# A change to a kernel

A Trainium2 kernel in Tile for eight cores. Each change is traced through the code before it is run; then its result is given, and at the end why.

## The inputs

From the reference program:

~~~python
D_MODEL = 1024
BATCH = 1
SEQ = 1024
DEPTH = 1
N_MEM = 256
EPS = 1e-6
MLSTM_HEADS = 4
MLSTM_HEAD_DIM = D_MODEL // 4
MLSTM_WIDTH = MLSTM_HEADS * MLSTM_HEAD_DIM
QKV_BLOCK = 4
CONV_WIDTH = 4
CHUNK = 64
ATTN_HEADS = 8
ATTN_HEAD_DIM = D_MODEL // 16
ATTN_WIDTH = ATTN_HEADS * ATTN_HEAD_DIM
ROPE_DIM = ATTN_HEAD_DIM // 4
ROPE_THETA = 500000.0
DILATED_PATTERNS = ((128, 1), (512, 4), (2048, 16))
BAND_BLOCK = 128
XATTN_HEADS = 4
XATTN_HEAD_DIM = D_MODEL // 8
XATTN_WIDTH = XATTN_HEADS * XATTN_HEAD_DIM
MIX_WIDTH = MLSTM_WIDTH + ATTN_WIDTH + XATTN_WIDTH
IN_SIZES = [MLSTM_WIDTH] * 3 + [ATTN_WIDTH] * 4 + [XATTN_WIDTH] * 2
IN_WIDTH = sum(IN_SIZES)
IN_OFFSETS = [int(o) for o in np.cumsum(IN_SIZES)[:-1]]
kernel_name = "hymba_mlstm_dilated_memory_block"
_first_inputs = setup_float32
_narrow_inputs = setup_float32
~~~

The reference program's inputs, by name, type and shape, before any split over the cores:

~~~text
x: bfloat16 [1, 1024, 1024]
mem: bfloat16 [1, 256, 1024]
g_norm: bfloat16 [1, 1024]
w_in: bfloat16 [1, 1024, 6144]
conv_w: bfloat16 [1, 4, 1024]
conv_b: bfloat16 [1, 1024]
w_q_blk: bfloat16 [1, 256, 4, 4]
w_k_blk: bfloat16 [1, 256, 4, 4]
w_v_blk: bfloat16 [1, 256, 4, 4]
w_gate: bfloat16 [1, 3072, 8]
b_gate: bfloat16 [1, 8]
g_head: bfloat16 [1, 1024]
skip: bfloat16 [1, 1024]
g_mem: bfloat16 [1, 1024]
w_mem_kv: bfloat16 [1, 1024, 1024]
w_out: bfloat16 [1, 2048, 1024]
g_final: bfloat16 [1024]
~~~

## The kernel

This version passes the check below. Parts that the changes do not touch are left out, as marked.

~~~python
import math
import numpy as np
import concourse.bass as bass
from concourse import mybir
from concourse.replica_groups import get_cc_xor_peer_info
F32 = mybir.dt.float32
BF16 = mybir.dt.bfloat16
ACT = mybir.ActivationFunctionType
ALU = mybir.AluOpType
AX = mybir.AxisListType
S = 1024
D = 1024
EPS = 1e-6
NEG = -30000.0
def input_shard_spec():
    head = ("core_a", "core_b")
    return {
        "conv_w": (None, None, head),
        "conv_b": (None, head),
        "w_q_blk": (None, head, None, None),
        "w_k_blk": (None, head, None, None),
        "w_v_blk": (None, head, None, None),
        "g_head": (None, head),
        "skip": (None, head),
    }
def _tables():
# ... lines 27 to 42 left out
    rope = np.stack([np.tile(cs, (2, 1)), np.tile(sn, (2, 1))], axis=1)
# ... lines 44 to 69 left out
def kernel(tc, ins, outs):
# ... lines 71 to 91 left out
    POOL = [mybir.EngineType.Pool]
    def route(arm, rank):
        p = get_cc_xor_peer_info(arm.logical, (arm.logical % 8) ^ rank)
        return dict(pid=p.peer_pid, routing_id=p.peer_routing_id, dma_engine_mask=p.peer_dma_mask)
    def arrivals(arm, rank):
        x_ = (arm.logical % 8) ^ rank
        return bin(get_cc_xor_peer_info(arm.logical ^ x_, x_).peer_dma_mask).count("1")
    from contextlib import ExitStack
    with ExitStack() as es:
        cpool = es.enter_context(tc.tile_pool(name="consts", bufs=1))
        big = es.enter_context(tc.tile_pool(name="big", bufs=1))
        wk = es.enter_context(tc.tile_pool(name="work", bufs=2))
        sm = es.enter_context(tc.tile_pool(name="small", bufs=4))
        ps = es.enter_context(tc.tile_pool(name="ps", bufs=4, space=bass.MemoryType.PSUM))
        ps2 = es.enter_context(tc.tile_pool(name="ps2", bufs=2, space=bass.MemoryType.PSUM))
        def after(dma, first):
            tc.add_manual_dep(
                dma.ins, first.ins.name,
                mybir.DependencyInfo(mybir.DependencyClass.Sync, mybir.DependencyReason.DATA),
                reason="bulk loads behind the exchange",
            )
        cb = cpool.tile([128, 292], BF16, name="cb")
        nc.sync.dma_start(out=cb[:], in_=cb_d[:, :])
        cf = cpool.tile([128, 512], F32, name="cf")
        nc.sync.dma_start(out=cf[:], in_=cf_d[:, :])
        vec = cpool.tile([32, 128], BF16, name="vec")
        nc.gpsimd.dma_start(out=vec[0:8, :], in_=ins["g_norm"][0].rearrange("(a b) -> a b", b=128))
        nc.gpsimd.dma_start(out=vec[8:16, :], in_=ins["g_mem"][0].rearrange("(a b) -> a b", b=128))
        nc.gpsimd.dma_start(out=vec[16:24, :], in_=ins["conv_w"][0].rearrange("w (t b) -> (w t) b", b=128))
        nc.gpsimd.dma_start(out=vec[24:26, :], in_=ins["conv_b"][0].rearrange("(t b) -> t b", b=128))
        nc.gpsimd.dma_start(out=vec[26:28, :], in_=ins["g_head"][0].rearrange("(t b) -> t b", b=128))
        nc.gpsimd.dma_start(out=vec[28:30, :], in_=ins["skip"][0].rearrange("(t b) -> t b", b=128))
        blkw = cpool.tile([128, 2, 3, 4], BF16, name="blkw")
        for i, nm in enumerate(("w_q_blk", "w_k_blk", "w_v_blk")):
# ... lines 126 to 128 left out
        for g in range(2):
            t = big.tile([128, 4, D], BF16, name=f"xrow{g}")
            xt += [t[:, j, :] for j in range(4)]
        def xload(lb):
            hh = h if lb < 4 else ho
            nc.sync.dma_start(out=xt[lb], in_=x[bass.ds(hh * 128 + 256 * (lb % 4), 128), :])
        for lb in range(4):
            xload(lb)
        xh = big.tile([16, D], BF16, name="xh")
# ... lines 138 to 140 left out
        def wload(name, offs, eng):
            t = big.tile([128, 8, sum(n for _, n in offs)], BF16, name=name)
            o = 0
            dmas = []
            for src, n in offs:
                dmas.append(
                    eng.dma_start(out=t[:, :, o : o + n], in_=w_in[:, bass.ds(src, n)].rearrange("(k p) c -> p k c", p=128))
                )
                o += n
            return t, dmas
        w_xm, _ = wload("w_xm", [(m * 256, 256)], nc.sync)
        hs_ = cpool.tile([128, 2], F32, name="hs_")
        nc.sync.dma_start(out=hs_[:], in_=hs_d[bass.ds(h, 1), :, :].rearrange("o p c -> p (o c)"))
        eh = cpool.tile([8, 512], F32, name="eh")
        nc.sync.dma_start(out=eh[:], in_=eh_d[bass.ds(h, 1), :, :].rearrange("o p c -> p (o c)"))
        wgt = cpool.tile([128, 3, 2, 8], BF16, name="wgt")
# ... lines 157 to 165 left out
        rope = cpool.tile([128, 2, S], BF16, name="rope")
        nc.sync.dma_start(out=rope[:], in_=rope_d[bass.ds(h, 1), :, :, :].rearrange("o p b c -> p (o b) c"))
        bgb = cpool.tile([128, 2], BF16, name="bgb")
        nc.sync.dma_start(out=bgb[:, 0:1], in_=ins["b_gate"][0][bass.ds(m, 1)].partition_broadcast(128))
        nc.sync.dma_start(out=bgb[:, 1:2], in_=ins["b_gate"][0][bass.ds(m + 4, 1)].partition_broadcast(128))
        amask = cpool.tile([128, S], F32, name="amask")
        nc.sync.dma_start(out=amask[:], in_=amask_d[:, :])
        def late_loads(first):
            dmas = []
            w_x, d = wload("w_x", [(5120 + m * 128, 128), (5632 + m * 128, 128)], nc.sync)
            dmas += d
            memt = big.tile([128, 2, D], BF16, name="memt")
            dmas.append(nc.sync.dma_start(out=memt[:], in_=mem.rearrange("(b p) d -> p b d", p=128)))
            w_kvt = big.tile([128, 8, 256], BF16, name="w_kvt")
            for i in range(2):
                dmas.append(
                    nc.sync.dma_start(
                        out=w_kvt[:, :, 128 * i : 128 * i + 128],
                        in_=w_kv[:, bass.ds(m * 128 + 512 * i, 128)].rearrange("(k p) c -> p k c", p=128),
                    )
                )
            w_o = {}
            for i in (3, 2, 0, 1):
                w_o[i] = big.tile([128, 4, D], BF16, name=f"w_o{i}", **({"tag": f"xrow{i}"} if i < 2 else {}))
# ... lines 190 to 197 left out
            xres = big.tile([128, D], BF16, name="xres")
            dmas.append(nc.sync.dma_start(out=xres[:], in_=x[bass.ds(pid * 128, 128), :]))
            gfin = cpool.tile([128, D], BF16, name="gfin")
            dmas.append(nc.sync.dma_start(out=gfin[:], in_=ins["g_final"][:].partition_broadcast(128)))
            for i, d in enumerate(dmas):
                after(d, first if i < 2 else dmas[i - 2])
            return w_x, memt, w_kvt, w_o, xres, gfin
        ident = cb[:, 0:128]
        perm = cb[:, 128:256]
# ... lines 207 to 211 left out
        mhalf = cpool.tile([128, 8], F32, name="mhalf")
        nc.vector.memset(mhalf[:], -0.5)
        onecol = cpool.tile([128, 8], F32, name="onecol")
        nc.vector.memset(onecol[:], 1.0)
        zcol = cpool.tile([8, 1], F32, name="zcol")
        nc.vector.memset(zcol[:], 0.0)
        pre = cpool.tile([128, 9], F32, name="pre")
        nc.vector.memset(pre[:, 0:1], 0.0)
        carry = cpool.tile([1, 9], F32, name="carry")
        nc.vector.memset(carry[:, 0:1], 0.0)
        def fold_g(wt, n, g, eng):
            for k in range(8):
                eng.tensor_scalar(wt[:, k, 0:n], wt[:, k, 0:n], g[:, k : k + 1], 1.0, ALU.mult, ALU.mult)
        def weave(main, fill):
            owed = 0.0
            for w in main:
                owed += w
                while owed > 0:
                    try:
                        owed -= next(fill)
                    except StopIteration:
                        break
        late = []
        def flush():
            while late:
                late.pop(0)()
        def chain(*gens):
            for g in gens:
                yield from g
        def drain(g):
            for _ in g:
                pass
        def mix(a, b, share):
            owed = 0.0
            for c in a:
                yield c
                owed += c * share + 0.05
                while owed > 0:
                    try:
                        d = next(b)
                    except StopIteration:
                        break
                    owed -= d
                    yield d
            yield from b
        ORDERED = {mybir.EngineType.PE, mybir.EngineType.Activation, mybir.EngineType.DVE}
        es.enter_context(tc.manual_schedule(engines=ORDERED))
        def small_weights():
            for t in range(2):
                pb = ps.tile([128, 3, 128], BF16, tag="mm", name="pb")
# ... lines 262 to 265 left out
            pa = ps.tile([128, 512], F32, tag="mm", name="pa")
# ... lines 267 to 272 left out
            yield 0.5
            nc.scalar.activation(AQ[:].rearrange("p t c -> p (t c)"), pa[:, 0:256], ACT.Copy, scale=0.25 / 16.0)
            for t in range(2):
                for kind in range(2):
# ... lines 277 to 280 left out
        AQ = cpool.tile([128, 2, 128], BF16, name="AQ")
        WG = cpool.tile([128, 2, 2, 16], BF16, name="WG")
        class Rows:
            def __init__(self, src, n, dst):
                self.src, self.n, self.dst = src, n, dst
            def square(self, on_act):
                n = self.n
                self.ss = sm.tile([128, 1], F32, tag="ss", name="ss", bufs=10)
                if on_act:
                    junk = wk.tile([128, D], BF16, tag="P", name="junk")
                    nc.scalar.activation(junk[0:n, :], self.src, ACT.Square, accum_out=self.ss[0:n, :])
                else:
                    junk = wk.tile([128, D], BF16, tag="hs", name="junk", bufs=1)
                    nc.vector.tensor_tensor_reduce(
                        junk[0:n, :], self.src, self.src, 1.0, 0.0, ALU.mult, ALU.add, self.ss[0:n, :]
                    )
            def mean(self):
                n = self.n
                ms = sm.tile([128, 1], F32, tag="ms", name="ms", bufs=10)
                nc.vector.tensor_scalar(ms[0:n, :], self.ss[0:n, :], 1.0 / D, EPS, ALU.mult, ALU.add)
                self.rs = sm.tile([128, 1], F32, tag="rs", name="rs", bufs=10)
                nc.gpsimd.tensor_tensor(self.rs[0:n, :], ms[0:n, :], mhalf[0:n, 0:1], ALU.pow)
            def scale(self):
                n = self.n
                self.xn = wk.tile([128, D], BF16, tag="PT", name="xn", bufs=3)
                nc.vector.tensor_scalar(self.xn[0:n, :], self.src, self.rs[0:n, :], None, ALU.mult)
            def transpose(self):
                n = self.n
                self.pt = ps.tile([128, 8, 128], BF16, tag="mm", name="pt")
                for k in range(8):
                    nc.tensor.transpose(self.pt[:, k, 0:n], self.xn[0:n, 128 * k : 128 * k + 128], ident[0:n, 0:n])
            def store(self, on_act):
                src = self.pt[:, :, 0 : self.n]
                if len(self.dst.shape) == 4:
                    src = src.rearrange("p k (j c) -> p k j c", j=4)
                if on_act:
                    nc.scalar.copy(self.dst, src)
                else:
                    nc.vector.tensor_copy(self.dst, src)
        xT = big.tile([128, 8, 4 * 132 + 512], BF16, name="xT")
# ... lines 321 to 330 left out
        own[1].mean()
        own[0].scale()
        own[0].transpose()
        own[3].square(False)
        own[1].scale()
        own[1].transpose()
        own[2].mean()
        own[3].mean()
        halo.mean()
        own[0].store(True)
        own[2].scale()
        own[2].transpose()
        own[1].store(False)
        halo.scale()
        halo.transpose()
        own[3].scale()
        pv = ps.tile([128, 32], BF16, tag="mm", name="pv")
        nc.tensor.transpose(pv[:, 0:30], vec[0:30, :], ident[0:30, 0:30])
        vv = cpool.tile([128, 32], F32, name="vv")
        nc.vector.tensor_copy(vv[:, 0:30], pv[:, 0:30])
        gn = vv[:, 0:8]
        gm = vv[:, 8:16]
        hb = cpool.tile([128, 2], F32, name="hb")
        gsk = cpool.tile([128, 4], F32, name="gsk")
        nc.vector.tensor_scalar(hb[:], vv[:, 24:26], 0.5, None, ALU.mult)
        nc.vector.tensor_scalar(gsk[:, 0:2], vv[:, 26:28], 0.5, None, ALU.mult)
        nc.vector.tensor_scalar(gsk[:, 2:4], vv[:, 28:30], 0.25, None, ALU.mult)
        fold_g(w_xm, 256, gn, nc.vector)
        halo.store(False)
        own[2].store(True)
# ... lines 361 to 366 left out
        BD = cpool.tile([128, 2, 3, 128], BF16, name="BD")
        BDT = cpool.tile([128, 2, 3, 128], BF16, name="BDT")
        for t in range(2):
            for i in range(3):
                nc.gpsimd.tensor_tensor(
                    BD[:, t, i, :].rearrange("p (n d) -> p n d", d=4),
                    blkw[:, t, i, :].unsqueeze(1).broadcast_to([128, 32, 4]),
# ... lines 374 to 376 left out
        dg = cpool.tile([128, 2, 4, 128], BF16, name="dg")
        for t in range(2):
            for w in range(4):
                nc.gpsimd.tensor_scalar(dg[:, t, w, :], ident, vv[:, 16 + 2 * w + t : 17 + 2 * w + t], 1.0, ALU.mult, ALU.mult)
        smallw = small_weights()
        xm = big.tile([128, 2, 4, 132], BF16, name="xm")
        kvo = big.tile([128, 1024 + 1028], BF16, name="kvo")
        kvr = big.tile([128, 1024 + 1028], BF16, name="kvr")
# ... lines 385 to 389 left out
        for t in range(2):
            for hf in range(2):
                p = ps.tile([128, 2, 132], F32, tag="mm", name="p")
# ... lines 393 to 403 left out
        for t in range(2):
            p = ps.tile([128, 512], F32, tag="mm", name="p")
# ... lines 406 to 410 left out
            u = wk.tile([128, 512], BF16, tag="u", name="u")
            nc.scalar.activation(u[:], p[:], ACT.Tanh, bias=hb[:, t : t + 1], scale=0.5)
            u1 = wk.tile([128, 512], BF16, tag="u1", name="u1")
            nc.vector.tensor_scalar(u1[:], u[:], 1.0, None, ALU.add)
            nc.vector.scalar_tensor_tensor(xco[:, t, :], p[:], vv[:, 24 + t : 25 + t], u1[:], ALU.add, ALU.mult)
            oth[t].scale()
        for g in range(2):
            p = ps.tile([128, 2, 256], F32, tag="mm", name="p")
            for b in range(2):
                for t in range(2):
                    nc.tensor.matmul(
                        p[:, b, 128 * t : 128 * t + 128], xm[:, t, 2 * g + b, 4:132], BD[:, t, 2, :], start=True, stop=True
                    )
            nc.scalar.activation(vmo[:, 2 * g : 2 * g + 2, 0:256], p[:], ACT.Copy, scale=0.5)
        gsend = cpool.tile([16, 512], BF16, name="gsend")
        p = ps.tile([128, 512], F32, tag="mm", name="p")
# ... lines 427 to 437 left out
        grecv = cpool.tile([16, 512], BF16, name="grecv")
# ... lines 439 to 442 left out
        with tc.collective(replica_groups=groups, shared_outs=[kvr[:]], sems=1, stream="p") as cc:
            for arm in tc.SwitchCoreId(POOL, n=128):
                mate = (arm.logical % 8) ^ 1
                cc.remote_dma(kvr[:], kvo[:], remote_sem=cc.sems[0], **route(arm, mate))
                cc.wait_inc(cc.sems[0], arrivals(arm, mate), acquire=[kvr[:]])
        w_x, memt, w_kvt, w_o, xres, gfin = late_loads(gcopy)
        fold_g(w_at, 256, gn, nc.gpsimd)
        fold_g(w_zo, 512, gn, nc.gpsimd)
        qm = big.tile([128, 2, 512], BF16, name="qm")
        def f_q():
            for t in range(2):
                p = ps.tile([128, 512], F32, tag="mm", name="p")
                nc.tensor.matmul(p[:], AQ[:, t, :], xco[:, t, :], start=True, stop=True)
                nc.scalar.copy(qm[:, t, :], p[:])
                yield 0.25
        def f_oth():
            oth[2].scale()
            for j in (1, 2, 3):
                oth[j].transpose()
                if j == 1:
                    oth[3].scale()
                yield 0.5
                oth[j].store(False)
        qk = big.tile([128, S], BF16, name="qk")
        kT = big.tile([64, S], BF16, name="kT")
        va = big.tile([128, 8, 64], BF16, name="va")
        sza = big.tile([128, 8, 64], BF16, name="sza")
        def cols(o, k):
            return xo[:, k, :, 4:132] if o == 0 else xr[:, k, :].rearrange("p (j c) -> p j c", j=4)
        def glob(ap, hh):
            if len(ap.shape) == 2:
                ap = ap.rearrange("p (j b c) -> p j b c", b=2, c=128)
            else:
                ap = ap.rearrange("p (j b) c -> p j b c", b=2)
            return ap[:, :, bass.ds(hh, 1), :].rearrange("p j b c -> p (j b) c")
        qr = [None, None]
        def f_qk(o):
            p = ps.tile([128, 4, 128], F32, tag="mm", name="p")
            for k in range(8):
                nc.tensor.matmul(p[:], w_at[:, k, 0:128], cols(o, k), start=(k == 0), stop=(k == 7))
                if k in (1, 3, 5):
                    yield 0.5
            qr[o] = wk.tile([128, 4, 128], BF16, tag="qr", name="qr")
            nc.scalar.copy(qr[o][:], p[:])
            yield 0.5
        def f_rope():
            for o in range(2):
                sl = slice(512 * o, 512 * o + 512)
                p2 = ps.tile([128, 4, 128], F32, tag="mm", name="p2")
                nc.tensor.matmul(
                    p2[:].rearrange("p j c -> p (j c)"), perm, qr[o][:].rearrange("p j c -> p (j c)"), start=True, stop=True
                )
                t2 = wk.tile([128, 4, 128], BF16, tag="t2", name="t2")
                nc.gpsimd.tensor_tensor(t2[:], qr[o][:], rope[:, 0, sl].rearrange("p (j c) -> p j c", j=4), ALU.mult)
                t1 = wk.tile([128, 4, 128], BF16, tag="t1", name="t1")
                nc.vector.tensor_tensor(t1[:], p2[:], rope[:, 1, sl].rearrange("p (j c) -> p j c", j=4), ALU.mult)
                nc.gpsimd.tensor_tensor(glob(qk[:], h if o == 0 else ho), t1[:], t2[:], ALU.add)
                yield 0.25
            nc.vector.tensor_copy(kT[:], qk[64:128, :])
        def f_v(o):
            for hh in (h if o == 0 else ho,):
                p = ps.tile([128, 4, 128], F32, tag="mm", name="p")
                for b in range(4):
                    for k in range(8):
                        nc.tensor.matmul(
                            p[:, b, :], cols(o, k)[:, b, :], w_at[:, k, 128:256], start=(k == 0), stop=(k == 7)
                        )
                    if b < 3:
                        yield 0.5
                nc.scalar.activation(glob(va[:], hh), p[:, :, 0:64], ACT.Copy, scale=0.5)
                u = wk.tile([128, 4, 64], BF16, tag="u", name="u")
                nc.scalar.activation(u[:], p[:, :, 64:128], ACT.Tanh, scale=0.5)
                flush()
                late.append(
                    lambda hh=hh, u=u, p=p: nc.vector.scalar_tensor_tensor(
                        glob(sza[:], hh), u[:], 1.0, p[:, :, 64:128], ALU.add, ALU.mult
                    )
                )
                yield 0.5
        zm = big.tile([128, 2, 512], BF16, name="zm")
        om = big.tile([128, 4, 256], BF16, name="om")
        sgz = big.tile([128, 2, 2, 512], BF16, name="sgz", tag="w_xm")
        skz = sgz[:, 0, :, :]
        gz = sgz[:, 1, :, :]
        def f_z():
            for t in range(2):
                p = ps.tile([128, 512], F32, tag="mm", name="p")
                for k in range(8):
                    nc.tensor.matmul(
                        p[:].rearrange("p (j c) -> p j c", j=4), w_zo[:, k, 128 * t : 128 * t + 128], cols(0, k),
                        start=(k == 0), stop=(k == 7),
                    )
                    if k == 3:
                        yield 1.0
                nc.gpsimd.tensor_scalar(skz[:, t, :], xco[:, t, :], gsk[:, 2 + t : 3 + t], 1.0, ALU.mult, ALU.mult)
                u = wk.tile([128, 512], BF16, tag="u", name="u")
                nc.scalar.activation(u[:], p[:], ACT.Tanh, scale=0.5)
                flush()
                def silu_z(t=t, u=u, p=p):
                    nc.vector.scalar_tensor_tensor(zm[:, t, :], u[:], 1.0, p[:], ALU.add, ALU.mult)
                    nc.gpsimd.tensor_tensor(skz[:, t, :], skz[:, t, :], zm[:, t, :], ALU.mult)
                    nc.gpsimd.tensor_scalar(gz[:, t, :], zm[:, t, :], gsk[:, t : t + 1], 1.0, ALU.mult, ALU.mult)
                late.append(silu_z)
                yield 1.0
        def f_om():
            for g in range(2):
                p = ps.tile([128, 2, 256], F32, tag="mm", name="p")
                for b in range(2):
                    j = 2 * g + b
                    for k in range(8):
                        nc.tensor.matmul(
                            p[:, b, :], xo[:, k, j, 4:132], w_zo[:, k, 256:512], start=(k == 0), stop=(k == 7)
                        )
                    if b == 0:
                        yield 1.0
                omg = om[:, 2 * g : 2 * g + 2, :]
                nc.scalar.activation(omg, p[:], ACT.Tanh, scale=0.5)
                nc.gpsimd.tensor_scalar(omg, omg, 1.0, 1.0, ALU.add, ALU.mult)
                flush()
                yield 1.0
        al = cpool.tile([128, 3, 4], F32, name="al")
        bb = big.tile([128, 512], F32, name="bb")
        bm = big.tile([128, 4, 128], F32, name="bm")
        em = cpool.tile([128, 4], F32, name="em")
        def g_chain():
            pg = ps.tile([128, 4, 2, 2], F32, tag="mm", name="pg")
# ... lines 569 to 575 left out
            bg = sm.tile([128, 2], F32, tag="bg", name="bg")
            nc.vector.tensor_copy(bg[:], bgb[:])
            fg = sm.tile([128, 8], F32, tag="fg", name="fg")
            nc.vector.tensor_scalar(fg[:], pgv[:, :, 1], bg[:, 1:2], None, ALU.add)
            af = sm.tile([128, 8], F32, tag="af", name="af")
            nc.vector.scalar_tensor_tensor(af[:], fg[:], -1.0, fg[:], ALU.mult, ALU.min)
            ef = sm.tile([128, 8], F32, tag="ef", name="ef")
            nc.scalar.activation(ef[:], af[:], ACT.Exp)
            lnf = sm.tile([128, 8], F32, tag="lnf", name="lnf")
            nc.scalar.activation(lnf[:], ef[:], ACT.Ln, bias=1.0)
            nc.scalar.preload_act_table_set("exp_and_others")
            li = sm.tile([128, 8], F32, tag="li", name="li")
            nc.vector.tensor_scalar(li[:], pgv[:, :, 0], bg[:, 0:1], None, ALU.add)
            lf = sm.tile([128, 8], F32, tag="lf", name="lf")
            nc.vector.scalar_tensor_tensor(lf[:], fg[:], 0.0, lnf[:], ALU.min, ALU.subtract)
            nc.vector.tensor_tensor_scan(pre[:, 1:9], onecol[:], lf[:], 0.0, ALU.mult, ALU.add)
            yield 1.8
            pF = ps.tile([128, 8], F32, tag="mm", name="pF")
            nc.tensor.matmul(pF[:], trif, lf[:], start=True, stop=False)
            nc.tensor.matmul(pF[:], onesf, pre[:, 0:8], start=False, stop=True)
            at = sm.tile([128, 8], F32, tag="at", name="at")
            nc.vector.tensor_tensor(at[:], li[:], pF[:], ALU.subtract)
            Ft = sm.tile([128, 8], F32, tag="Ft", name="Ft")
            nc.vector.tensor_copy(Ft[:], pF[:])
            yield 0.8
            pr = ps.tile([8, 128], F32, tag="mm", name="pr")
            nc.tensor.transpose(pr[:], at[:], identf)
            loc = sm.tile([8, 128], F32, tag="loc", name="loc", bufs=1)
            nc.vector.tensor_tensor_scan(loc[:], zcol[:].broadcast_to([8, 128]), pr[:], 0.0, ALU.max, ALU.max)
            atv = at[:].rearrange("p (j b) -> p j b", b=2)
            nc.vector.tensor_copy(al[:, 0, :], atv[:, :, bass.ds(h, 1)].rearrange("p j b -> p (j b)"))
            nc.vector.tensor_copy(al[:, 1, :], atv[:, :, bass.ds(ho, 1)].rearrange("p j b -> p (j b)"))
            yield 0.9
            pl = ps.tile([1, 8], F32, tag="mm", name="pl")
            nc.tensor.matmul(pl[:], loc[:, 127:128], identf[0:8, 0:8], start=True, stop=True)
            nc.vector.tensor_tensor_scan(carry[:, 1:9], zcol[0:1, :].broadcast_to([1, 8]), pl[:], 0.0, ALU.max, ALU.max)
            nc.vector.tensor_scalar(al[:, 2, :], al[:, 1, :], hs_[:, 1:2], None, ALU.add)
            yield 0.7
            pcol = ps.tile([8, 1], F32, tag="mm", name="pcol")
            nc.tensor.matmul(pcol[:], carry[0:1, 0:8], onesf[0:1, 0:1], start=True, stop=True)
            cmx = sm.tile([8, 128], F32, tag="cmx", name="cmx", bufs=1)
            nc.vector.tensor_tensor(cmx[:], loc[:], pcol[:].broadcast_to([8, 128]), ALU.max)
            yield 0.7
            pb_ = ps.tile([128, 512], F32, tag="mm", name="pb_")
            for j in range(4):
                cs = slice(128 * j, 128 * j + 128)
                nc.tensor.matmul(pb_[:, cs], eh[:, cs], cmx[:], start=True, stop=True)
            pm = ps.tile([128, 8], F32, tag="mm", name="pm")
            nc.tensor.transpose(pm[:], cmx[:], identf[0:8, 0:8])
            nc.scalar.copy(bb[:], pb_[:])
            nc.vector.tensor_tensor(
                bm[:], pb_[:].rearrange("p (j c) -> p j c", j=4), trim.unsqueeze(1).broadcast_to([128, 4, 128]), ALU.add
            )
            mo = sm.tile([128, 8], F32, tag="mo", name="mo")
            nc.vector.tensor_tensor(mo[:], pm[:], Ft[:], ALU.add)
            nc.scalar.activation(
                em[:], mo[:].rearrange("p (j b) -> p j b", b=2)[:, :, bass.ds(h, 1)].rearrange("p j b -> p (j b)"),
                ACT.Exp, scale=-1.0,
            )
            yield 1.2
        WT = big.tile([128, 2, 4, 512], BF16, name="WT")
        def w_chain():
            pend = None
            for o in range(2):
                xk = xco if o == 0 else xcr
                for i in range(4):
                    c0 = 128 * i
                    E_ = wk.tile([128, 512], BF16, tag="E", name="E_", bufs=3)
                    if o == 0:
                        nc.scalar.activation(E_[:, c0 : c0 + 128], bm[:, i, :], ACT.Exp, bias=al[:, 0, i : i + 1])
                    else:
                        nc.scalar.activation(E_[:, c0 : c0 + 128], bb[:, c0 : c0 + 128], ACT.Exp, bias=al[:, 2, i : i + 1])
                    if i < 3:
                        nc.scalar.activation(
                            E_[:, c0 + 128 : 512], bb[:, c0 + 128 : 512], ACT.Exp, bias=al[:, o, i : i + 1]
                        )
                    p = ps.tile([128, 512], F32, tag="mm", name="p")
                    for t in range(2):
                        nc.tensor.matmul(
                            p[:, c0:512], xk[:, t, c0 : c0 + 128], qm[:, t, c0:512], start=(t == 0), stop=(t == 1)
                        )
                    nc.vector.tensor_tensor(WT[:, o, i, c0:512], p[:, c0:512], E_[:, c0:512], ALU.mult)
                    yield 0.5
        yTj = big.tile([128, 4, 2, 128], BF16, name="yTj")
        def h_chain():
            pv4 = ps2.tile([128, 4, 256], F32, tag="big", name="pv4")
            pden = ps.tile([128, 4], F32, tag="mm", name="pden")
            for j in range(4):
                n = 0
                for o in range(2):
                    vk = vmo if o == 0 else vmr
                    for i in range(j + 1):
                        lhs = WT[:, o, i, 128 * j : 128 * j + 128]
                        nc.tensor.matmul(pv4[:, j, :], lhs, vk[:, i, 0:256], start=(n == 0), stop=(n == 2 * j + 1))
                        n += 1
            for j in range(4):
                n = 0
                for o in range(2):
                    vk = vmo if o == 0 else vmr
                    for i in range(j + 1):
                        lhs = WT[:, o, i, 128 * j : 128 * j + 128]
                        nc.tensor.matmul(pden[:, j : j + 1], lhs, vk[:, i, 256:257], start=(n == 0), stop=(n == 2 * j + 1))
                        n += 1
            h0 = wk.tile([128, 4, 256], F32, tag="hs", name="h0", bufs=1)
            hsum = sm.tile([128, 4], F32, tag="hsum", name="hsum")
            for j in range(4):
                nc.vector.tensor_tensor_reduce(
                    h0[:, j, :], pv4[:, j, :], om[:, j, :], 1.0, 0.0, ALU.mult, ALU.add, hsum[:, j : j + 1]
                )
            nm = sm.tile([128, 4], F32, tag="nm", name="nm")
            nc.vector.tensor_scalar(nm[:], hsum[:], -1.0 / 256.0, None, ALU.mult)
            dm = sm.tile([128, 4], F32, tag="dm", name="dm")
            nc.vector.scalar_tensor_tensor(dm[:], pden[:], -1.0, em[:], ALU.mult, ALU.max)
            nc.vector.tensor_tensor(dm[:], pden[:], dm[:], ALU.max)
            rd = sm.tile([128, 4], F32, tag="rd", name="rd")
            nc.vector.reciprocal(rd[:], dm[:])
            yield 0.5
            ssq = sm.tile([128, 4], F32, tag="ssq", name="ssq")
            for j in range(4):
                junk = wk.tile([128, 256], BF16, tag="o1", name="junk")
                nc.scalar.activation(junk[:], h0[:, j, :], ACT.Square, bias=nm[:, j : j + 1], accum_out=ssq[:, j : j + 1])
                yield 0.5
            ve = sm.tile([128, 4], F32, tag="ve", name="ve")
            nc.vector.scalar_tensor_tensor(ve[:], ssq[:], 1.0 / 256.0, rd[:], ALU.mult, ALU.mult)
            nc.vector.tensor_tensor(ve[:], ve[:], rd[:], ALU.mult)
            nc.vector.tensor_scalar(ve[:], ve[:], EPS, None, ALU.add)
            rv = sm.tile([128, 4], F32, tag="rv", name="rv")
            nc.gpsimd.tensor_tensor(rv[:], ve[:], mhalf[:, 0:4], ALU.pow)
            nc.gpsimd.tensor_tensor(rv[:], rv[:], rd[:], ALU.mult)
            nmr = sm.tile([128, 4], F32, tag="nmr", name="nmr")
            nc.gpsimd.tensor_tensor(nmr[:], rv[:], nm[:], ALU.mult)
            hn = wk.tile([128, 4, 256], BF16, tag="hn", name="hn", bufs=1)
            for j in range(4):
                nc.gpsimd.tensor_scalar(hn[:, j, :], h0[:, j, :], rv[:, j : j + 1], nmr[:, j : j + 1], ALU.mult, ALU.add)
            yield 3.5
            for jj in range(2):
                pt = ps.tile([128, 2, 2, 128], BF16, tag="mm", name="pt")
                for j2 in range(2):
                    for t in range(2):
                        nc.tensor.transpose(pt[:, j2, t, :], hn[:, 2 * jj + j2, 128 * t : 128 * t + 128], ident)
                cs = slice(256 * jj, 256 * jj + 256)
                yT = wk.tile([128, 2, 2, 128], BF16, tag="yT", name="yT")
                nc.vector.tensor_tensor(yT[:], pt[:], gz[:, :, cs].rearrange("p t (j c) -> p j t c", j=2), ALU.mult)
                nc.gpsimd.tensor_tensor(
                    yTj[:, 2 * jj : 2 * jj + 2, :, :], yT[:], skz[:, :, cs].rearrange("p t (j c) -> p j t c", j=2), ALU.add
                )
                yield 1.0
        ya = big.tile([128, 8, 64], BF16, name="ya")
        att = {}
        def a_scores(qb):
            L = 128 * (qb + 1)
            pS = ps2.tile([128, S], F32, tag="big", name="pS")
            for c0 in range(0, L, 512):
                n = min(512, L - c0)
                nc.tensor.matmul(
                    pS[:, c0 : c0 + n], qk[0:64, 128 * qb : 128 * qb + 128], kT[:, c0 : c0 + n], start=True, stop=True
                )
            sm_t = wk.tile([128, S], F32, tag="sm_t", name="sm_t")
            mxa = sm.tile([128, 1], F32, tag="mxa", name="mxa")
            nc.vector.tensor_tensor_reduce(
                sm_t[:, 0:L], pS[:, 0:L], amask[:, S - L : S], -0.125, 3.0e38, ALU.add, ALU.min, mxa[:]
            )
            la = sm.tile([128, 1], F32, tag="la", name="la")
            P = wk.tile([128, S], BF16, tag="P", name="P")
            nc.scalar.activation(P[:, 0:L], sm_t[:, 0:L], ACT.Exp, bias=mxa[:], scale=-1.0, accum_out=la[:])
            att[qb] = [P, la]
        def a_transpose(qb):
            P, la = att[qb]
            rla = sm.tile([128, 1], F32, tag="rla", name="rla")
            nc.vector.reciprocal(rla[:], la[:])
            pt = ps.tile([128, 8, 128], BF16, tag="mm", name="pt")
            for b in range(qb + 1):
                nc.tensor.transpose(pt[:, b, :], P[:, 128 * b : 128 * b + 128], ident)
            PT = wk.tile([128, 8, 128], BF16, tag="PT", name="PT", bufs=3)
            nc.scalar.copy(PT[:, 0 : qb + 1, :], pt[:, 0 : qb + 1, :])
            att[qb] = [PT, rla]
        def a_out(qb):
            PT, rla = att[qb]
            po = ps.tile([128, 64], F32, tag="mm", name="po")
            for b in range(qb + 1):
                nc.tensor.matmul(po[:], PT[:, b, :], va[:, b, :], start=(b == 0), stop=(b == qb))
            nc.vector.scalar_tensor_tensor(ya[:, qb, :], po[:], rla[:], sza[:, qb, :], ALU.mult, ALU.mult)
        def f_att():
            for i in range(10):
                if i < 8:
                    a_scores(i)
                    yield 0.07 * (i + 1)
                if 1 <= i < 9:
                    a_transpose(i - 1)
                    yield 0.07 * i
                if i >= 2:
                    a_out(i - 2)
                    yield 0.04 * (i - 1)
        mT = big.tile([128, 8, 256], BF16, name="mT")
        kx = big.tile([128, 256], BF16, name="kx")
        vx = big.tile([128, 2, 128], BF16, name="vx")
        qx = big.tile([128, 512], BF16, name="qx")
        szx = big.tile([128, 512], BF16, name="szx")
        yx = big.tile([128, 512], BF16, name="yx")
        px = big.tile([128, 4, 256], BF16, name="px")
        pxT = big.tile([128, 2, 512], BF16, name="pxT")
        memrows = [Rows(memt[:, b, :], 128, mT[:, :, 128 * b : 128 * b + 128]) for b in range(2)]
        def mem_norm():
            for r in memrows:
                r.square(True)
            for r in memrows:
                r.mean()
        def f_x1():
            mem_norm()
            fold_g(w_kvt, 256, gm, nc.vector)
            yield 0.0
            for r in memrows:
                r.scale()
            for r in memrows:
                r.transpose()
                r.store(False)
                yield 0.5
            p = ps.tile([128, 512], F32, tag="mm", name="p")
            for k in range(8):
                nc.tensor.matmul(p[:, 0:256], w_kvt[:, k, 0:128], mT[:, k, :], start=(k == 0), stop=(k == 7))
                if k == 3:
                    yield 0.5
            nc.scalar.copy(kx[:], p[:, 0:256])
            yield 0.5
            p = ps.tile([128, 2, 128], F32, tag="mm", name="p")
            for b in range(2):
                for k in range(8):
                    nc.tensor.matmul(
                        p[:, b, :], mT[:, k, 128 * b : 128 * b + 128], w_kvt[:, k, 128:256], start=(k == 0), stop=(k == 7)
                    )
                if b == 0:
                    yield 0.5
            nc.scalar.activation(vx[:], p[:], ACT.Copy, scale=0.5)
            yield 0.5
        def f_x2():
            fold_g(w_x, 256, gn, nc.vector)
            p = ps.tile([128, 4, 128], F32, tag="mm", name="p")
            for k in range(8):
                nc.tensor.matmul(p[:], w_x[:, k, 0:128], cols(0, k), start=(k == 0), stop=(k == 7))
                if k == 3:
                    yield 1.0
            nc.scalar.copy(qx[:], p[:].rearrange("p j c -> p (j c)"))
            yield 1.0
            p = ps.tile([128, 4, 128], F32, tag="mm", name="p")
            for k in range(8):
                nc.tensor.matmul(p[:], w_x[:, k, 128:256], cols(0, k), start=(k == 0), stop=(k == 7))
                if k == 3:
                    yield 1.0
            pf = p[:].rearrange("p j c -> p (j c)")
            u = wk.tile([128, 512], BF16, tag="u", name="u")
            nc.scalar.activation(u[:], pf, ACT.Tanh, scale=0.5)
            yield 1.0
            nc.vector.scalar_tensor_tensor(szx[:], u[:], 1.0, pf, ALU.add, ALU.mult)
        def f_x3():
            psx = ps2.tile([128, 4, 256], F32, tag="big", name="psx")
            for j in range(4):
                nc.tensor.matmul(psx[:, j, :], qx[:, 128 * j : 128 * j + 128], kx[:], start=True, stop=True)
            xs = 128.0 ** -0.5
            mx = sm.tile([128, 4], F32, tag="mx", name="mx")
            nc.vector.tensor_reduce(mx[:], psx[:], AX.X, ALU.max)
            nmx = sm.tile([128, 4], F32, tag="nmx", name="nmx")
            nc.vector.tensor_scalar(nmx[:], mx[:], -xs, None, ALU.mult)
            lx = sm.tile([128, 4], F32, tag="lx", name="lx")
            for j in range(4):
                nc.scalar.activation(
                    px[:, j, :], psx[:, j, :], ACT.Exp, bias=nmx[:, j : j + 1], scale=xs, accum_out=lx[:, j : j + 1]
                )
            yield 0.5
            rlx = sm.tile([128, 4], F32, tag="rlx", name="rlx")
            nc.vector.reciprocal(rlx[:], lx[:])
            for j in range(4):
                nc.vector.tensor_scalar(px[:, j, :], px[:, j, :], rlx[:, j : j + 1], None, ALU.mult)
            yield 0.0
            pt = ps.tile([128, 2, 512], BF16, tag="mm", name="pt")
            for j in range(4):
                for b in range(2):
                    nc.tensor.transpose(pt[:, b, 128 * j : 128 * j + 128], px[:, j, 128 * b : 128 * b + 128], ident)
            nc.vector.tensor_copy(pxT[:], pt[:])
            yield 0.5
            p = ps.tile([128, 512], F32, tag="mm", name="p")
            for b in range(2):
                nc.tensor.matmul(p[:], vx[:, b, :], pxT[:, b, :], start=(b == 0), stop=(b == 1))
            nc.vector.tensor_tensor(yx[:], p[:], szx[:], ALU.mult)
            yield 0.5
        rym = big.tile([128, 4, 256], BF16, name="rym")
        ryx = big.tile([128, 4, 128], BF16, name="ryx")
        rya = big.tile([128, 8, 64], BF16, name="rya")
        done = set()
        def mark(name, gen):
            yield from gen
            done.add(name)
        def until(name, fill):
            while name not in done:
                next(fill, None)
        fill = chain(
            f_q(), mix(chain(f_qk(0), f_v(0)), f_oth(), 0.6), f_qk(1), f_rope(), mix(f_v(1), f_x1(), 1.0),
        )
        spent = 0.0
        while spent < 3.0:
            spent += next(fill)
        weave(g_chain(), fill)
        flush()
        fa = mark("att", f_att())
        fill = chain(
            fill, mix(chain(mark("om", f_om()), f_x2(), mark("z", f_z()), mark("x", f_x3())), fa, 0.45)
        )
        weave(w_chain(), fill)
        until("om", fill)
        flush()
        with tc.collective(replica_groups=groups, shared_outs=[rym[:], rya[:], ryx[:]], sems=3, stream="y") as cc:
            sm_, sa_, sx_ = cc.sems
            hc = h_chain()
            owed = next(hc)
            until("z", fill)
            flush()
            weave(hc, fill)
            for arm in tc.SwitchCoreId(POOL, n=128):
                r = arm.logical % 8
                for j in range(4):
                    cc.remote_dma(
                        rym[:, r // 2, :], yTj[:, j, :, :].rearrange("p t c -> p (t c)"), remote_sem=sm_,
                        **route(arm, 2 * j + r % 2),
                    )
            until("att", fill)
            inc_a = cc.remote_dma_broadcast_einops(rya[:], ya[:], remote_sem=sa_, rearrange="R p S c -> S p R c")
            until("x", fill)
            for arm in tc.SwitchCoreId(POOL, n=128):
                r = arm.logical % 8
                for j in range(4):
                    cc.remote_dma(
                        ryx[:, r // 2, :], yx[:, 128 * j : 128 * j + 128], remote_sem=sx_,
                        **route(arm, 2 * j + r % 2),
                    )
                inc = sum(arrivals(arm, 2 * q + r % 2) for q in range(4))
                cc.wait_inc(sm_, inc, acquire=[rym[:]])
                cc.wait_inc(sa_, inc_a, acquire=[rya[:]])
                cc.wait_inc(sx_, inc, acquire=[ryx[:]])
        def ytile(kt):
            if kt >= 12:
                return ryx[:, kt - 12, :]
            if kt >= 8:
                return yTa[:, kt - 8, :]
            return rym[:, kt // 2, 128 * (kt % 2) : 128 * (kt % 2) + 128]
        pO = ps2.tile([128, D], F32, tag="big", name="pO")
        order = list(range(0, 8)) + list(range(12, 16))
        for i, kt in enumerate(order):
            for c in range(2):
                nc.tensor.matmul(
                    pO[:, 512 * c : 512 * c + 512], ytile(kt), w_o[kt // 4][:, kt % 4, 512 * c : 512 * c + 512],
                    start=(i == 0), stop=False,
                )
        yTa = big.tile([128, 4, 128], BF16, name="yTa")
        pt = ps.tile([128, 4, 128], BF16, tag="mm", name="pt")
        for kt in range(4):
            nc.tensor.transpose(pt[:, kt, :], rya[:, 2 * kt : 2 * kt + 2, :].rearrange("p r c -> p (r c)"), ident)
        nc.vector.tensor_copy(yTa[:], pt[:])
        xgs = big.tile([128, 2, D], F32, name="xgs", tag="w_zo")
        xg = xgs[:, 0, :]
        xsum = xgs[:, 1, :]
        sf = sm.tile([128, 2], F32, tag="sf", name="sf")
        for c in range(2):
            cs = slice(512 * c, 512 * c + 512)
            for kt in range(8, 12):
                nc.tensor.matmul(pO[:, cs], ytile(kt), w_o[kt // 4][:, kt % 4, cs], start=False, stop=(kt == 11))
            nc.vector.tensor_tensor(xsum[:, cs], pO[:, cs], xres[:, cs], ALU.add)
            junk = wk.tile([128, 512], BF16, tag="P", name="junk")
            nc.scalar.activation(junk[:], xsum[:, cs], ACT.Square, accum_out=sf[:, c : c + 1])
            nc.vector.tensor_tensor(xg[:, cs], xsum[:, cs], gfin[:, cs], ALU.mult)
        msf = sm.tile([128, 1], F32, tag="msf", name="msf")
        nc.vector.tensor_tensor(msf[:], sf[:, 0:1], sf[:, 1:2], ALU.add)
        nc.vector.tensor_scalar(msf[:], msf[:], 1.0 / D, EPS, ALU.mult, ALU.add)
        rf = sm.tile([128, 1], F32, tag="rf", name="rf")
        nc.gpsimd.tensor_tensor(rf[:], msf[:], mhalf[:, 0:1], ALU.pow)
        fin = big.tile([128, D], BF16, name="fin")
        nc.vector.tensor_scalar(fin[:, 0:640], xg[:, 0:640], rf[:], None, ALU.mult)
        nc.scalar.activation(fin[:, 640:D], xg[:, 640:D], ACT.Copy, scale=rf[:])
        allr = big.tile([128, 8, D], BF16, name="allr", tag="xT")
        with tc.collective(replica_groups=groups, shared_outs=[allr[:]], sems=4, stream="f") as cc:
            for arm in tc.SwitchCoreId(POOL, n=128):
                r = arm.logical % 8
                if r:
                    cc.remote_dma(allr[:, r, :], fin[:], remote_sem=cc.sems[r // 2], **route(arm, 0))
                else:
                    cc.wait_entry_barrier(synchronizes=[allr[:]])
                    for g in range(4):
                        lo = 1 if g == 0 else 2 * g
                        inc = sum(arrivals(arm, q) for q in range(lo, 2 * g + 2))
                        cc.wait_inc(cc.sems[g], inc, acquire=[allr[:, lo : 2 * g + 2, :]])
        with tc.If(pid == 0):
            nc.sync.dma_start(out=out[0:128, :], in_=fin[:])
            nc.sync.dma_start(out=out[128:256, :], in_=allr[:, 1, :])
            for g in range(1, 4):
                nc.sync.dma_start(
                    out=out[256 * g : 256 * g + 256, :].rearrange("(r p) c -> p r c", p=128),
                    in_=allr[:, 2 * g : 2 * g + 2, :],
                )
~~~

## The check

Each version is built for the chip and then run in the instruction-level simulator with its race detector on. The run must end, and the outputs must be finite and agree with the reference within bounds. A version can fail by a data race, a semaphore race, a deadlock, NaN or inf, wrong values, a read of memory that it has not written, or a refusal by the build. The simulator fills memory that was never written with NaN and refuses most reads of bytes that still belong to an earlier tile. Tile gives a tile its slot at its first write; tiles of one tag take their slots in the order in which the code first writes them, while other ready work may be reordered; a deadlock over slots is found when the kernel is built.

## Change 1, to the kernel above

~~~diff
--- before.py
+++ after.py
@@ -775,17 +775,19 @@
         px = big.tile([128, 4, 256], BF16, name="px")
         pxT = big.tile([128, 2, 512], BF16, name="pxT")
         memrows = [Rows(memt[:, b, :], 128, mT[:, :, 128 * b : 128 * b + 128]) for b in range(2)]
+        def mem_scale():
+            for r in memrows:
+                r.scale()
+            fold_g(w_kvt, 256, gm, nc.gpsimd)
+            fold_g(w_x, 256, gn, nc.gpsimd)
+            yield 0.0
         def mem_norm():
             for r in memrows:
                 r.square(True)
             for r in memrows:
                 r.mean()
+            yield 0.0
         def f_x1():
-            mem_norm()
-            fold_g(w_kvt, 256, gm, nc.vector)
-            yield 0.0
-            for r in memrows:
-                r.scale()
             for r in memrows:
                 r.transpose()
                 r.store(False)
@@ -808,7 +810,6 @@
             nc.scalar.activation(vx[:], p[:], ACT.Copy, scale=0.5)
             yield 0.5
         def f_x2():
-            fold_g(w_x, 256, gn, nc.vector)
             p = ps.tile([128, 4, 128], F32, tag="mm", name="p")
             for k in range(8):
                 nc.tensor.matmul(p[:], w_x[:, k, 0:128], cols(0, k), start=(k == 0), stop=(k == 7))
@@ -868,7 +869,7 @@
             while name not in done:
                 next(fill, None)
         fill = chain(
-            f_q(), mix(chain(f_qk(0), f_v(0)), f_oth(), 0.6), f_qk(1), f_rope(), mix(f_v(1), f_x1(), 1.0),
+            f_q(), mix(chain(f_qk(0), f_v(0)), f_oth(), 0.6), f_qk(1), mem_norm(), f_rope(), f_v(1), mem_scale(),
         )
         spent = 0.0
         while spent < 3.0:
@@ -877,7 +878,7 @@
         flush()
         fa = mark("att", f_att())
         fill = chain(
-            fill, mix(chain(mark("om", f_om()), f_x2(), mark("z", f_z()), mark("x", f_x3())), fa, 0.45)
+            fill, mix(chain(mark("om", f_om()), f_x1(), mark("z", f_z()), f_x2(), mark("x", f_x3())), fa, 0.45)
         )
         weave(w_chain(), fill)
         until("om", fill)
~~~

### Trace

1. Hunks in order.
 - `mem_scale` is new: two `r.scale()` calls (tag `PT`, bufs=3), then Pool folds of `w_kvt` and `w_x`. `mem_norm` gains a yield. `f_x1` loses its norm, fold and scales, and begins at `r.transpose()`.
 - `f_x2` loses its fold.
 - First fill: `mem_norm()` after `f_qk(1)`; `f_v(1), mem_scale()` replace the mix with `f_x1`.
 - Second fill: `f_x1` sits after `om`, and `f_x2` after `z`, all mixed with `fa`.

2. Folds. `eng.tensor_scalar(wt..., g..., 1.0, mult, mult)` on Pool reads and writes SBUF only: `w_kvt`, `w_x`, and `gm`/`gn` from `vv`, which is SBUF. No PSUM operand. Both folds are emitted before the matmuls that read the weights, so Tile tracks the dependency. Legal.

3. Data order. `mT` is stored in `f_x1` before its K and V matmuls; `kx`, `vx` precede `f_x3`; `qx`, `szx` from `f_x2` precede `f_x3` in the chain. `until("z")` runs into `f_x2`'s first half before `flush()`; that opens one `mm` tile beside z's pending `p`. No name is read before it is written.

4. Does tag `PT` still suffice? `xn` uses `tag="PT", bufs=3`; `a_transpose` writes `PT` under the same tag. After `mem_scale`, xn0 and xn1 hold two slots until `r.transpose()` in `f_x1`, now behind `om`. PT(0) takes the third, as the `oth` rows were transposed earlier. PT(1) is written in `a_transpose(1)`, and `f_att` emits `a_out(0)` only after it. So PT(1)'s `nc.scalar.copy` must wait until `a_out(0)` on PE has read PT(0). That alone is not a cycle: `a_out(0)` does not read PT(1). The question is what stands before it on PE.

5. Emission position by the weights. The first loop spends exactly 3.0: q 0.5, then qk, oth, qk, oth, qk at 0.5 each. `g_chain` (1.8+0.8+0.9+0.7+0.7+1.2 = 6.1) pulls 6.5: 3.0 rest of the mix, 2.0 qk(1), 0.5 rope, 1.0 of `f_v(1)`. Two `f_v(1)` items remain. The hidden `g_chain` lines precede its first yield.

6. `weave(w_chain(), fill)`, 0.5 per iteration, code of the iteration first:
 - w1: third `f_v(1)` item, owed 0.
 - w2: last `f_v(1)` item, owed 0; its `sza` lambda sits in `late`, holding that `p`.
 - w3: `mem_scale` (0.0), then om's first half (1.0), owed -0.5.
 - w4: owed 0, nothing.
 - w5: mix owes 1.0*0.45+0.05 = 0.5: scores0 0.07, scores1 0.14, transpose0 0.07, scores2 0.21, leaving 0.01, so transpose1 0.14, owed -0.13.
 - w6: 0.37, mix is at -0.13, so om's second half (1.0), owed -0.63.
 - w7: -0.13, nothing.
 - w8: 0.37, then `a_out(0)`.

7. PE order is therefore: transposes of `pt`(1), w6's `p`, om's b=1 matmuls, w7's `p`, w8's `p`, then `po`. All are tag `mm`, bufs=4. ACT order: copy to PT(1), then w6's `E_` exps, om's `Tanh`, w7's and w8's exps. PE, Activation and DVE are in `ORDERED`, so ACT does not pass the blocked copy; the Trainium skill's PSUM page likewise states a strict FIFO for ScalarE.

8. Count `mm` while the copy waits. `pt`(1) is freed only by that copy. om's `p` is freed by `Tanh`, behind it. w6's and w7's `p` are freed by DVE products with `E_`, whose exps are behind it. These four fill the tag. `f_v(1)`'s `p` holds one too, since its `late` operation is emitted by om's `flush()`, after w6's product on DVE. So w8's `p`, at the latest, gets no slot, and `po` follows it on PE.

9. The cycle: PT(1) copy waits for PT(0)'s release; that needs `a_out(0)`; PE stands earlier at w7's or w8's matmul for an `mm` slot; those slots need ACT beyond the PT(1) copy. xn0 and xn1 would break it, but their transposes follow om's remaining items on PE. Before the change both were transposed in the earlier mix, before any attention, leaving three slots for PT.

10. Weighing: the operand and data checks close; the slot cycle follows from fixed emission order and does not depend on timing. Left-out lines do not enter the count. The forecast is a deadlock over slots, found at build.

Verdict before the run: it deadlocks (chance of passing: 5 in 100).

### Result

The version deadlocked.

~~~text
concourse.bass_interp.DeadlockException: Deadlock detected!
Tile allr_3038 (needed by I-3040, InstRemoteDMABroadcastHostgenTriggerAnt from kernel.py::954) is waiting for a slot of tag 'xT' of pool 'big' (bufs=1); all of that tag's slots are held by xT_189.
Tile PT_1127 (needed by I-1128, InstTensorCopy from kernel.py::750) is waiting for a slot of tag 'PT' (without tag= or offset=, a tile's tag is its name) of pool 'work' (bufs=3); all of that tag's slots are held by PT_1112, xn_1050, xn_1052.
Tile p_1150 (needed by I-1151, InstMatmult from kernel.py::654) is waiting for a slot of tag 'mm' of pool 'ps' (bufs=4); all of that tag's slots are held by p_1070, p_1132, p_992, pt_1124.
If the tiles on a line above must be live at the same time, raise bufs= for their tag or give some of them another tag.
Core 0, ins I-1130, InstActivation from kernel.py::647 deadlocked waiting for instruction I-1128, InstTensorCopy from kernel.py::750 to start in instruction I-1130
Core 0, ins I-1131, InstActivation from kernel.py::649 deadlocked waiting for instruction I-1130, InstActivation from kernel.py::647 to start in instruction I-1131
Core 0, ins I-1135, InstTensorTensor from kernel.py::657 deadlocked waiting for instruction I-1131, InstActivation from kernel.py::649 to complete in instruction I-1135
Core 0, ins I-1135, InstTensorTensor from kernel.py::657 deadlocked waiting for instruction I-1130, InstActivation from kernel.py::647 to complete in instruction I-1135
Core 0, ins I-1144, InstActivation from kernel.py::559 deadlocked waiting for instruction I-1131, InstActivation from kernel.py::649 to start in instruction I-1144
Core 0, ins I-1145, InstTensorScalarPtr from kernel.py::560 deadlocked waiting for instruction I-1144, InstActivation from kernel.py::559 to complete in instruction I-1145
Core 0, ins I-1146, InstTensorScalarPtr from kernel.py::517 deadlocked waiting for instruction I-1135, InstTensorTensor from kernel.py::657 to start in instruction I-1146
[cut]
~~~

## Trying a fix

Steps 8 and 9 found it: PT_1127 is PT(1), shut out by PT_1112, xn_1050 and xn_1052; p_1150 is w7's tile, facing p_992 (f_v(1)), p_1070 (om), pt_1124 and p_1132 (w6). Scaling memt in place keeps mem_scale early without PT slots.

~~~diff
--- before.py
+++ after.py
@@ -301,7 +301,7 @@
                 self.rs = sm.tile([128, 1], F32, tag="rs", name="rs", bufs=10)
                 nc.gpsimd.tensor_tensor(self.rs[0:n, :], ms[0:n, :], mhalf[0:n, 0:1], ALU.pow)
-            def scale(self):
+            def scale(self, inplace=False):
                 n = self.n
-                self.xn = wk.tile([128, D], BF16, tag="PT", name="xn", bufs=3)
+                self.xn = self.src if inplace else wk.tile([128, D], BF16, tag="PT", name="xn", bufs=3)
                 nc.vector.tensor_scalar(self.xn[0:n, :], self.src, self.rs[0:n, :], None, ALU.mult)
             def transpose(self):
@@ -778,5 +778,5 @@
         def mem_scale():
             for r in memrows:
-                r.scale()
+                r.scale(True)
             fold_g(w_kvt, 256, gm, nc.gpsimd)
             fold_g(w_x, 256, gn, nc.gpsimd)
~~~

PT then serves only attention there: after transpose(i) at most PT(i-1) and PT(i) are unread, and three slots hold them. The write over memt has the same elements as its read, follows the squares, and no printed line needs the raw rows later. No space is added. With the copies free to run, the mm tiles drain in emitted order. The remaining risk is a slot cycle later in the reordered x1, z and x2 pieces, which the recount does not show. Chance of passing: 88 in 100.

The patched version passed the check.

The pass confirms that the build orders the patched version and its outputs agree; the patched version was not run on a chip. The patch cures the fault for the check and keeps the early `mem_scale`. It gives up only the raw contents of `memt`, which no printed line reads afterwards. The forecast's fear of a later slot cycle did not come true. A separate tag for these two `xn` tiles would be another place, but only if SBUF space were first freed for its two slots.

## Why change 1 failed

The rule comes from the deadlock message: a tile waits until a slot of its tag is free. A tile whose release is emitted behind other users of the tag has to be counted against all of them. In the passing kernel `r.scale()` and `r.transpose()` stood together in the first fill, ahead of all attention, so the memory rows had given their `PT` slots back by then. The line about tag `xT` is a consequence.

On a chip. The build stops while the instructions are being ordered, so no program exists and nothing reaches a chip.

The trace in hindsight. The forecast was right, by the right cause. Step 8 decided it, on the orders set out in steps 6 and 7. Its words "These four fill the tag", counting w7's `p`, are false: the fourth holder is `f_v(1)`'s `p`, which the step names only afterwards, and w7's `p` is the tile that waits. The bound "w8's `p`, at the latest" still holds; the tile that gets no slot is already w7's. The weights recount correctly: 3.0, then 6.5 against 6.1, with `a_out(0)` in w8. The message confirms the three `PT` holders of step 4. Step 5 rests on the left-out `g_chain` lines holding no further yield; the instruction order in the message agrees with that. The pass of the patched version, which takes only the two memory rows off `PT`, bears out step 9.

To carry over. When a change separates the write of a pooled tile from the operation that frees it, list what is emitted between them under the same tag, and follow each engine's order to see whether the blocked write holds back, directly or through a second tag, the operation that would free its slot.
